# A change to a kernel

A Trainium2 kernel in raw Bass. Each change is traced through the code before it is run; then its result is given, and at the end why.

## The inputs

From the reference program:

~~~python
D_MODEL = 1024
BATCH = 1
SEQ = 512
DEPTH = 2
N_A_LAYERS = DEPTH // 2
N_B_LAYERS = DEPTH - N_A_LAYERS
D_FF = 2816
RMS_EPS = 1e-6
RWKV_HEAD_DIM = 64
RWKV_HEADS = D_MODEL // RWKV_HEAD_DIM
D_DECAY_LORA = 64
D_AAA_LORA = 64
D_MV_LORA = 32
D_GATE_LORA = 64
GN_EPS = 64e-5
DIL_GROUPS = ((128, 1), (512, 4), (2048, 16))
N_GROUPS = len(DIL_GROUPS)
ATTN_HEAD_DIM = 64
ATTN_HEADS = D_MODEL // ATTN_HEAD_DIM
Q_WIDTH = N_GROUPS * ATTN_HEADS * ATTN_HEAD_DIM
NEG_INF = -1e30
kernel_name = "rwkv7_yoco_dilated_macaron"
_drawn_inputs = setup_inputs
def setup_inputs(seed: int = 0) -> dict:
    key = jax.random.key(seed)
    ks = iter(jax.random.split(key, 40))
    f32 = jnp.float32
    D, F, NA, NB = D_MODEL, D_FF, N_A_LAYERS, N_B_LAYERS
    H, N = RWKV_HEADS, RWKV_HEAD_DIM
    def nrm(shape, scale):
        return jax.random.normal(next(ks), shape, f32) * scale
    def gain(shape):
        return 1.0 + nrm(shape, 0.02)
    def unif(shape, lo, hi):
        return jax.random.uniform(next(ks), shape, f32, lo, hi)
    return {
        "x": nrm((BATCH, SEQ, D), 1.0),
        "ffn_norm": gain((DEPTH, 2, D)),
        "ffn_w_in": nrm((DEPTH, 2, D, 2 * F), D ** -0.5),
        "ffn_w_out": nrm((DEPTH, 2, F, D), F ** -0.5),
        "mix_norm": gain((DEPTH, D)),
        "rwkv_mu": unif((NA, 6, D), 0.0, 1.0),
        "rwkv_w_rkv": nrm((NA, 3, D, D), D ** -0.5),
        "rwkv_w0": unif((NA, D), -5.0, -1.0),
        "rwkv_w1": nrm((NA, D, D_DECAY_LORA), D ** -0.5),
        "rwkv_w2": nrm((NA, D_DECAY_LORA, D), 0.1 * D_DECAY_LORA ** -0.5),
        "rwkv_a0": nrm((NA, D), 0.1),
        "rwkv_a1": nrm((NA, D, D_AAA_LORA), D ** -0.5),
        "rwkv_a2": nrm((NA, D_AAA_LORA, D), 0.5 * D_AAA_LORA ** -0.5),
        "rwkv_v0": 1.0 + nrm((NA - 1, D), 0.1),
        "rwkv_v1": nrm((NA - 1, D, D_MV_LORA), D ** -0.5),
        "rwkv_v2": nrm((NA - 1, D_MV_LORA, D), 0.5 * D_MV_LORA ** -0.5),
        "rwkv_g1": nrm((NA, D, D_GATE_LORA), D ** -0.5),
        "rwkv_g2": nrm((NA, D_GATE_LORA, D), D_GATE_LORA ** -0.5),
        "rwkv_k_k": 0.85 + nrm((NA, D), 0.05),
        "rwkv_k_a": 1.0 + nrm((NA, D), 0.05),
        "rwkv_r_k": nrm((NA, H, N), 0.1),
        "rwkv_ln_w": gain((NA, D)),
        "rwkv_ln_b": nrm((NA, D), 0.02),
        "rwkv_w_o": nrm((NA, D, D), D ** -0.5),
        "kv_norm": gain((D,)),
        "w_kv": nrm((D, 2 * Q_WIDTH), D ** -0.5),
        "k_norm": gain((N_GROUPS, ATTN_HEAD_DIM)),
        "attn_w_q": nrm((NB, D, Q_WIDTH), D ** -0.5),
        "q_norm": gain((NB, N_GROUPS, ATTN_HEAD_DIM)),
        "attn_w_o": nrm((NB, ATTN_HEADS * ATTN_HEAD_DIM, D), (ATTN_HEADS * ATTN_HEAD_DIM) ** -0.5),
    }
def setup_inputs(seed=0):
    import zlib
    import numpy as np
    out = dict(_drawn_inputs(seed))
    spreads = {}
    factors = {'ffn_norm': 3.323,
     'mix_norm': 2.884,
     'rwkv_w1': 8.0,
     'rwkv_w2': 8.0,
     'rwkv_k_k': 3.06,
     'rwkv_ln_w': 5.329,
     'rwkv_ln_b': 5.223,
     'kv_norm': 8.0,
     'k_norm': 8.0,
     'q_norm': 8.0}
    for name, (base, spread) in spreads.items():
        noise = np.random.default_rng([zlib.crc32(name.encode()), seed]).standard_normal(out[name].shape)
        drawn = base * np.exp(spread * noise) if base else spread * noise
        out[name] = __import__('jax').numpy.asarray(drawn.astype(out[name].dtype))
    for name, factor in factors.items():
        out[name] = (out[name] * factor).astype(out[name].dtype)
    return out
~~~

## The kernel

This version passes the check below. Parts that the changes do not touch are left out, as marked.

~~~python
from contextlib import ExitStack
import numpy as np
import concourse.bass as bass
from concourse import mybir
F32 = mybir.dt.float32
F32R = mybir.dt.float32r
ALU = mybir.AluOpType
ACT = mybir.ActivationFunctionType
AX = mybir.AxisListType
BF16 = mybir.dt.bfloat16
NEG = -1e30
P = 128
SLOTS = 4
# ... lines 14 to 25 stand in the diff
    _, T, D = x_in.shape
    KT = D // P
    FF = a["ffn_w_out"].shape[2]
    FT = FF // P
    TB = T // P
# ... lines 31 to 36 left out
    with ctx:
# ... lines 38 to 42 left out
        bank = [ctx.enter_context(nc.psum_tensor(f"bank{i}", [P, 512], F32)) for i in range(8)]
        def tensors(stack, **shapes):
            return [stack.enter_context(nc.sbuf_tensor(n, [P, *sh], dt)) for n, (sh, dt) in shapes.items()]
        CH, HD = 64, 64
        NC, UNITS = T // CH, 2 * TB
        x, w_hi, ident, ones, par, stat = tensors(
            ctx, x=((KT, T), F32), w_hi=((SLOTS, CHUNK), F32R), ident=((P,), F32), ones=((P,), F32),
            par=((232,), F32), stat=((4, 16), F32))
        with ExitStack() as c:
            am, inv_x, inv_g = tensors(c, am=((2, UNITS, 4 * P), F32), inv_x=((2, 4, P), F32), inv_g=((2, 4, P), F32))
# ... lines 53 to 55 left out
        with ExitStack() as c:
            xg_hi, xg_lo, hid_hi, hid_lo, gate, up = tensors(
                c, xg_hi=((KT, T), F32R), xg_lo=((KT, T), F32R), hid_hi=((FT, T), F32R), hid_lo=((FT, T), F32R),
                gate=((2, T), F32), up=((2, T), F32))
        with ExitStack() as c:
            x_rows, par_rows = tensors(c, x_rows=((TB, D), F32), par_rows=((2, P), F32))
        with ExitStack() as c:
            with ExitStack() as c1:
                h, mixed, mix_hi, mix_lo, lora1 = tensors(
                    c1, h=((KT, T + 1), F32), mixed=((4, T), F32), mix_hi=((4, T), F32R), mix_lo=((4, T), F32R),
# ... lines 66 to 78 stand in the diff
            k_all, r_all, v_all, lora_u, lora2 = tensors(
                c, k_all=((KT, T), F32), r_all=((KT, T), F32), v_all=((TB, D), F32), lora_u=((3, T), F32),
                lora2=((2, D), F32))
        NG = a["k_norm"].shape[0]
        HEADS = D // HD
        with ExitStack() as c:
# ... lines 85 to 91 left out
            _, q_all = tensors(c, xg_again=((2 * KT, T), F32), q_all=((KT, NG, T), F32))
# ... lines 93 to 122 left out
        for i, (name, _) in enumerate(vectors):
            PAR[name] = i * KT
        ROWS_A = P // KT
        def col(name, k):
            return par[:, PAR[name] + k:PAR[name] + k + 1]
        PAR_QK = len(vectors) * KT
# ... lines 129 to 144 left out
        work_done = sem("work_done")
        work_read = [sem(f"work_read{i}") for i in range(2)]
        EVENTS = dict(
            undecay=1, decay=1, kkr=1, sq=1, scan_p=NC, scan_r=NC, floor=1, inv=1, spread_pre=1, tk=1, kp=1, kka=1, bt=1,
            kt=1, ar=4, pend=1, rk=1, firstm=2, first=2, t=10, x=10, g=10, gs=10, u=10, us=10, z=NC, zs=NC, sa=NC, sas=NC,
            st=NC - 1, decayed=NC - 2, state=NC - 1, y=NC, ys=1, ysq=1, ginv=1, groot=1, spread_post=1, yl=1, biased=1,
            y_hi=1, y_lo=1)
# ... lines 152 to 159 left out
        w_landed = [[sem(f"w_landed{i}_{h}") for h in range(2)] for i in range(SLOTS)]
# ... lines 161 to 187 left out
        keys_landed = [[sem(f"keys_landed{i}_{g}") for g in range(3)] for i in range(2)]
        values_landed = [[sem(f"values_landed{i}_{g}") for g in range(3)] for i in range(2)]
# ... lines 190 to 202 left out
        def load_chunk(sp, c, halves, i=None, step=0):
            s = c % SLOTS
            if i is not None or c >= SLOTS:
                sp.wait_ge(w_lo_ready, plus(c - SLOTS + 1, i, step))
# ... lines 207 to 214 left out
        def split_hi(act, c, i=None, step=0):
            s = c % SLOTS
            for h in range(2):
                act.wait_ge(w_landed[s][h], plus((c // SLOTS + 1) * 16, i, step * 16 // SLOTS))
            if i is not None or c >= SLOTS:
                act.wait_ge(w_used, plus(c - SLOTS + 1, i, step))
            act.activation(w_hi[:, s, :], w_raw[:, s, :], ACT.Copy).then_inc(w_hi_ready, 1)
        def split_lo(pool, c, i=None, step=0):
            s = c % SLOTS
            pool.wait_ge(w_hi_ready, plus(c + 1, i, step))
            pool.tensor_tensor(w_lo[:, s, :], w_raw[:, s, :], w_hi[:, s, :].bitcast(F32),
                               ALU.subtract).then_inc(w_lo_ready, 1)
# ... lines 227 to 252 left out
        def update_dve(dve, ph):
# ... lines 254 to 263 left out
                dve.scalar_tensor_tensor(x[:, m], bank[m][:, :], ph["scale"], x[:, m],
                                         ALU.mult, ALU.add).then_inc(x_new, 1)
            def low(m):
                dve.wait_ge(xg_hi_ready, KT * p + m + 1)
                dve.scalar_tensor_tensor(xg_lo[:, m], x[:, m], col(ph["gain"], m), xg_hi[:, m].bitcast(F32),
                                         ALU.mult, ALU.subtract).then_inc(xg_lo_ready, 1)
# ... lines 270 to 288 left out
        def update_act(act, ph):
# ... lines 290 to 292 left out
            for m in range(KT):
                act.wait_ge(x_new, KT * u + m + 1)
                if p is not None:
                    act.activation(xg_hi[:, m], x[:, m], ACT.Copy, scale=col(ph["gain"], m)).then_inc(xg_hi_ready, 1)
                if st is not None:
                    if KT * st + m >= 2:
                        act.wait_ge(ssq_ready, KT * st + m - 1)
                    act.activation(square[:, m % 2], x[:, m], ACT.Square).then_inc(sq_ready, 1)
# ... lines 301 to 353 left out
        def ffn_act(act, ph):
            n, c0 = ph["n"], ph["c0"]
            base = ph["nth"] * FT
            def silus(t, i=None):
                for f in range(2):
                    act.wait_ge(gate_scaled, plus(base + t + f + 1, i, 4))
                    act.activation(gate[:, f], gate[:, f], ACT.Silu).then_inc(silu_done, 1)
                for f in range(2):
                    act.wait_ge(hid_done, plus(base + t + f + 1, i, 4))
                    act.activation(hid_hi[:, bass.ds(plus(t + f, i, 4), 1), :], up[:, f:f + 1, :],
                                   ACT.Copy).then_inc(hid_hi_ready, 1)
# ... lines 365 to 381 left out
        def ffn_dve(dve, ph):
            n, c0 = ph["n"], ph["c0"]
            base = ph["nth"] * FT
            def evacuate(t, half, i=None):
# ... lines 386 to 394 left out
                for f in range(2):
                    dve.wait_ge(silu_done, plus(base + t + f + 1, i, 4))
                    dve.wait_ge(up_scaled, plus(base + t + f + 1, i, 4))
                    dve.tensor_tensor(up[:, f], gate[:, f], up[:, f], ALU.mult).then_inc(hid_done, 1)
                for f in range(2):
                    dve.wait_ge(hid_hi_ready, plus(base + t + f + 1, i, 4))
                    tile = bass.ds(plus(t + f, i, 4), 1)
                    dve.tensor_tensor(hid_lo[:, tile, :], up[:, f:f + 1, :], hid_hi[:, tile, :].bitcast(F32),
                                      ALU.subtract).then_inc(hid_lo_ready, 1)
# ... lines 404 to 414 left out
        def ffn_pe(pe, ph):
# ... lines 416 to 450 left out
            def rows(c, k, order, start=False, stop=False, i=None):
# ... lines 452 to 468 left out
        def start_load(sp):
# ... lines 470 to 472 left out
            for i, v in enumerate((a["k_norm"], a["q_norm"][0])):
                row = PAR_QK - P + i * NG
                for half in range(2):
                    sp.dma_start(par_rows[row:row + NG, 1, half * HD:(half + 1) * HD], v).then_inc(par_landed, 16)
            for b in range(TB):
                sp.dma_start(x_rows[:, b, :], x_in[0, b * P:(b + 1) * P, :]).then_inc(x_landed[b], 16)
        def start_pool(pool):
            pool.memset(ident[:, :], 0.0).then_inc(id_zero, 1)
# ... lines 481 to 484 left out
        def start_pe(pe):
# ... lines 486 to 495 left out
            pe.transpose(bank[0][:, 0:P], par_rows[:, 0, :], ident[:, :]).then_inc(par_turned, 1)
            pe.transpose(bank[1][:, 0:rows_b], par_rows[0:rows_b, 1, :], ident[0:rows_b, 0:rows_b]).then_inc(par_turned, 1)
        def start_act(act):
            rows_b = PAR_EXT - P
            act.wait_ge(par_turned, 2)
            act.activation(par[:, 0:P], bank[0][:, 0:P], ACT.Copy).then_inc(par_ready, 1)
            act.activation(par[:, P:P + rows_b], bank[1][:, 0:rows_b], ACT.Copy).then_inc(par_ready, 1)
# ... lines 503 to 505 left out
        HD = 64
        PAIRS_H = D // P
        CH = 64
        NC = T // CH
        UNITS = 2 * TB
# ... lines 511 to 515 left out
        LEVELS = [1, 2, 4, 8, 16, 32]
# ... lines 517 to 523 left out
        def mix_act(act, n, c0):
# ... lines 525 to 530 left out
            act.activation(mixed[:, s], h[:, k, 0:T], ACT.Copy, scale=col(f"mu{j}", k)).then_inc(shift_scaled, 1)
# ... lines 532 to 536 left out
        def mix_hi_act(act, n, c0):
# ... lines 538 to 541 left out
            act.activation(mix_hi[:, s], mixed[:, s], ACT.Copy).then_inc(mix_hi_ready, 1)
        def mix_lo_dve(dve, n):
            s, t = n % RING, n - LORA_TILES
            dve.wait_ge(mix_hi_ready, t + 1)
            dve.tensor_tensor(mix_lo[:, s], mixed[:, s], mix_hi[:, s].bitcast(F32),
                              ALU.subtract).then_inc(mix_lo_ready, 1)
        def rwkv_load(sp, ph):
# ... lines 549 to 555 left out
            sp.dma_start(lora2[0:HD, 0], a["rwkv_w2"][0]).then_inc(lora_landed, 16)
            sp.dma_start(lora2[HD:P, 0], a["rwkv_a2"][0]).then_inc(lora_landed, 16)
            sp.dma_start(lora2[0:HD, 1], a["rwkv_g2"][0]).then_inc(lora_landed, 16)
# ... lines 559 to 581 left out
        def lora_act(act, j):
            act.wait_ge(mix_used, KT * (j + 1))
            act.wait_ge(lora_zero, 2)
            if j == 0:
                act.activation(lora_u[0:HD, 0], bank[0][0:HD, :], ACT.Tanh).then_inc(lora_ready, 1)
            elif j == 1:
                act.activation(lora_u[HD:P, 1], bank[1][HD:P, :], ACT.Copy).then_inc(lora_ready, 1)
            else:
                act.activation(lora_u[0:HD, 2], bank[2][0:HD, :], ACT.Sigmoid).then_inc(lora_ready, 1)
        def copy_projection(act, i, c0):
            for m in range(8):
# ... lines 593 to 600 left out
                act.activation(dst, bank[m][:, :], ACT.Copy).then_inc(projection_copied, 1)
        def rwkv_project_dve(dve, ph):
# ... lines 603 to 608 left out
            dve.memset(lora_u[:, :, :], 0.0).then_inc(lora_zero, 1)
            dve.memset(lora2[:, 1], 0.0).then_inc(lora_zero, 1)
# ... lines 611 to 620 left out
        def rwkv_project_pe(pe, ph):
# ... lines 622 to 633 left out
            for i in range(3):
                for k in range(KT):
# ... lines 636 to 639 left out
                    for m in range(8):
# ... lines 641 to 649 left out
                            last = products_turned(pe, bank[m][:, :], s, m % 2 * 512,
                                                   mix_hi[:, ms, m // 2 * P:m // 2 * P + P],
                                                   mix_lo[:, ms, m // 2 * P:m // 2 * P + P], k == 0, k == KT - 1)
                        if k == KT - 1 and m < 7:
# ... lines 654 to 670 stand in the diff
        def work_free(pe, q, w):
            n = work_at[q, w]
            if n >= 2:
                pe.wait_ge(work_read[n % 2], n // 2)
        def work_full(eng, q, w):
            if q >= 0:
                eng.wait_ge(work_done, work_at[q, w] + 1)
        def read_work(ins, q, w):
            ins.then_inc(work_read[work_at[q, w] % 2], 1)
        def after_read(eng, q, w):
            if q >= 0:
                n = work_at[q, w]
                eng.wait_ge(work_read[n % 2], n // 2 + 1)
        def need(eng, name, q, n=None):
            per = EVENTS[name]
            if q >= 0 and per * q + (per if n is None else n) > 0:
                eng.wait_ge(S[name], per * q + (per if n is None else n))
        def done(ins, name):
# ... lines 689 to 712 stand in the diff
                                    ident[:, :])
            last.then_inc(work_done, 1)
# ... lines 715 to 728 stand in the diff
            work_full(act, q, "za")
# ... lines 730 to 764 stand in the diff
            done(dve.tensor_scalar(kkr[:, :], k_all[:, q], col("rwkv_k_k", q), None, ALU.mult), "kkr")
            need(dve, "pend", q - 1)
            need(dve, "decay", q)
            for c in range(NC):
                done(dve.tensor_tensor_scan(pcum[:, c, 1:CH + 1], dec[:, c * CH:(c + 1) * CH], ones[:, 0:CH],
                                            1.0, ALU.mult, ALU.mult), "scan_p")
# ... lines 771 to 776 stand in the diff
            need(dve, "floor", q)
# ... lines 778 to 784 stand in the diff
            read_work(dve.tensor_tensor(kkr[:, :], kkr[:, :], work_bank(q, "inorm")[:, :], ALU.mult), q, "inorm")
            after_read(dve, q, "za")
            after_read(dve, q, "inorm")
# ... lines 788 to 792 left out
            for hh in range(2):
                done(dve.scalar_tensor_tensor(chunks(ar[:, q % 2, hh, 0]), pcum[:, :, 0:CH], head_mask[:, 2 + hh:3 + hh],
                                              chunks(kkr[:, :]), ALU.mult, ALU.mult), "ar")
                done(dve.scalar_tensor_tensor(chunks(ar[:, q % 2, hh, 1]), pcum[:, :, 1:CH + 1], head_mask[:, hh:hh + 1],
                                              chunks(r_all[:, q]), ALU.mult, ALU.mult), "ar")
# ... lines 798 to 803 stand in the diff
            work_full(dve, q, "bonus")
            after_read(dve, q, "turn_v")
            if q >= 2:
                need(dve, "biased", q - 2)
            read_work(dve.tensor_tensor(bonus_v[:, q % 2], work_bank(q, "bonus")[:, :], vt[:, :], ALU.mult), q, "bonus")
        def pre_pool(pool, q, _):
# ... lines 810 to 813 left out
            need(pool, "scan_r", q)
            need(pool, "kka", q)
            done(pool.tensor_tensor(bt[:, :], bt[:, :], kt[:, :], ALU.mult), "bt")
# ... lines 817 to 825 stand in the diff
                o = work_bank(q, f"unit{u}")
# ... lines 827 to 855 stand in the diff
                done(dve.tensor_tensor(inv_u[:, q % 2, us, :], am[:, q % 2, us, 0:P],
                                       level_mask[:, 0:1, :].to_broadcast([P, BATCH, P]), ALU.mult), "firstm")
# ... lines 858 to 898 stand in the diff
                need(pe, "us", q)
                after_read(pe, q, "turn_k")
                after_read(pe, q, "turn_b")
            if c > 0:
                need(pe, "state", q, c)
            for hh in range(2):
                u, dst = hh * TB + b, bank[4][rows, hh * HD:(hh + 1) * HD]
                if c > 0:
                    pe.matmul(dst, ar[:, q % 2, hh, 0, b * P + o:b * P + o + CH], state[:, c % 2, :], start=True, stop=False)
# ... lines 908 to 918 stand in the diff
                              v_all[rows, b, q * P + hh * HD:q * P + (hh + 1) * HD], start=True, stop=False)
                    if hh == 0:
                        need(pe, "sas", q, c + 1)
                    last = pe.matmul(bank[6][hh * HD:(hh + 1) * HD, 0:HD],
                                     btok[rows, q % 2, b * P + hh * HD:b * P + (hh + 1) * HD],
                                     sas[rows, hh * HD:(hh + 1) * HD], start=False, stop=True)
                done(last, "st")
            else:
                need(pe, "sas", q, c + 1)
            if c == 0:
                need(pe, "ys", q - 1)
            for hh in range(2):
                u, dst = hh * TB + b, bank[7][hh * HD:(hh + 1) * HD, c * CH:(c + 1) * CH]
                if c > 0:
                    pe.matmul(dst, state[:, c % 2, :], ar[:, q % 2, hh, 1, b * P + o:b * P + o + CH], start=True, stop=False)
                pe.matmul(dst, v_all[:, b, q * P + hh * HD:q * P + (hh + 1) * HD], am[:, q % 2, u, 384 + o:384 + o + CH],
                          start=c == 0, stop=False)
# ... lines 936 to 955 stand in the diff
            nxt = state[:, (c + 1) % 2, :]
            if c == 0:
                need(dve, "y", q - 1)
                need(dve, "pend", q)
# ... lines 960 to 998 stand in the diff
            after_read(dve, q, "var")
# ... lines 1000 to 1010 stand in the diff
            need(dve, "biased", q)
            work_full(dve, q, "gate")
            ins = dve.tensor_tensor(ys[:, :], ys[:, :], work_bank(q, "gate")[:, :], ALU.mult)
            read_work(ins, q, "gate")
# ... lines 1015 to 1023 stand in the diff
            def chain(ins):
                nonlocal count
                count += 1
# ... lines 1027 to 1052 left out
                chain(pool.memset(head_mask[half * HD:(half + 1) * HD, i:i + 1], value))
            chain(pool.memset(pcum[:, :, 0:1], 1.0))
            pool.memset(zs[:, :], 0.0).then_inc(masks_ready, 1)
        def rwkv_act(act, ph):
# ... lines 1057 to 1063 stand in the diff
        def rwkv_dve(dve, ph):
            rwkv_project_dve(dve, ph)
# ... lines 1066 to 1077 stand in the diff
            rwkv_project_pe(pe, ph)
            pe.wait_ge(projection_copied, 24)
            pe.wait_ge(masks_ready, 1)
            for kind, q, n in steps:
# ... lines 1082 to 1106 left out
        def qkv_source(kind, g, hf, j):
            w, first = (a["attn_w_q"][0], 0) if kind == "q" else (a["w_kv"], 0 if kind == "k" else NG * D)
# ... lines 1109 to 1118 left out
        def store_group(sp, ph, gi):
            kind, g, hf = ph["groups"][gi]
# ... lines 1121 to 1132 left out
        def banks_free(pe, ph, gi, b):
            if gi < 2:
                return
            kind, g, hf = ph["groups"][gi - 2]
# ... lines 1137 to 1175 left out
        def qkv_act(act, ph):
            act.wait_ge(root_ready, ph["stat"] + 1)
            for gi, (kind, g, hf) in enumerate(ph["groups"]):
# ... lines 1179 to 1183 left out
                if kind == "v":
# ... lines 1185 to 1187 left out
                    for b in range(0, TB, 2):
                        act.activation(stage[:, gi % 2, b], bank[4 * (gi % 2) + b][:, :], ACT.Copy,
                                       scale=rs_col(g, b)).then_inc(v_even, 1)
                    continue
                n = NORMED[kind, g, hf]
                for b in range(TB):
                    if n > 0:
                        act.wait_ge(group_turned, TB * (n - 1) + b + 1)
                    act.activation(raw[:, b], bank[4 * (gi % 2) + b][:, :], ACT.Copy,
                                   scale=rs_col(g, b)).then_inc(group_raw, 1)
                for b in range(TB):
# ... lines 1199 to 1201 left out
                    act.activation(raw_sq[:, b % 2], raw[:, b], ACT.Square).then_inc(group_squared, 1)
                act.wait_ge(group_inv, n + 1)
                act.activation(group_stat[:, 3, :], group_stat[:, 2, :], ACT.Sqrt).then_inc(group_root, 1)
                for b in range(0, TB, 2):
# ... lines 1206 to 1208 left out
                    act.activation(*group_place(kind, g, hf, gi, b), ACT.Copy, **gain_of(kind, g)).then_inc(staged_even, 1)
# ... lines 1210 to 1261 left out
        def qkv_pool(pool, ph):
# ... lines 1263 to 1267 left out
            steps = attn_mask_steps(pool)
            pool.wait_ge(x_new, KT * (ph["x"] + 1))
            for t in range(max(n, len(steps))):
                if t < n:
                    split_lo(pool, c + t)
                if t < len(steps):
                    if t < n:
                        pool.wait_ge(w_lo_ready, c + t + 1)
                    steps[t]().then_inc(attn_mask_step, 1)
# ... lines 1277 to 1279 left out
        def attn_mask_steps(pool):
            causal, band = masks_f[:, 0], masks_f[:, 1]
            res = [lambda: pool.memset(masks_f[:, :, :], 0.0),
# ... lines 1283 to 1426 left out
        def attn_act(act, ph):
            qkv_act(act, ph)
            for i in range(NU + 2):
# ... lines 1430 to 1439 left out
                if i >= 2:
                    q, f, hh = UNITS_A[i - 2]
                    if hh == 1:
# ... lines 1443 to 1447 left out
                        act.activation(dst, src, ACT.Copy).then_inc(u_copied[f], 1)
                if 1 <= i <= NU:
# ... lines 1450 to 1452 left out
                    act.activation(probs_t[:, (i - 1) % 2, 0:4], bank[4][:, :].rearrange("p (n t) -> p n t", t=P),
                                   ACT.Copy).then_inc(turn_read[0], 1)
# ... lines 1455 to 1457 left out
            for q in range(PAIRS_H):
                act.wait_ge(weighted, 3 * (q + 1))
                act.activation(o_hl[:, q, 0], q_all[:, q, 0], ACT.Copy).then_inc(o_hi_ready, 1)
# ... lines 1461 to 1463 left out
        def attn_dve(dve, ph):
# ... lines 1465 to 1503 left out
            dve.tensor_tensor(joint[:, 1], joint[:, 0], neg0, ALU.subtract).then_inc(merged, 1)
            dve.tensor_tensor(joint[:, 2], joint[:, 0], neg1, ALU.subtract).then_inc(merged, 1)
# ... lines 1506 to 1522 left out
            for q in range(PAIRS_H):
# ... lines 1524 to 1532 left out
                dve.tensor_tensor(o_hl[:, q, 1], q_all[:, q, 0], o_hl[:, q, 0].bitcast(F32),
                                  ALU.subtract).then_inc(o_lo_ready, 1)
# ... lines 1535 to 1595 left out
        def _(sp):
# ... lines 1597 to 1601 left out
        def _(pool):
# ... lines 1603 to 1608 left out
        def _(act):
# ... lines 1610 to 1617 left out
        def _(dve):
# ... lines 1619 to 1625 left out
        def _(pe):
# ... lines 1627 to 1644 left out
~~~

## The check

Each version is built for the chip and then run in the instruction-level simulator with its race detector on. The run must end, and the outputs must be finite and agree with the reference within bounds. A version can fail by a data race, a semaphore race, a deadlock, NaN or inf, wrong values, a read of memory that it has not written, or a refusal by the build. The simulator fills memory that was never written with NaN and refuses most reads of bytes that still belong to an earlier tile.

## Change 1, to the kernel above

~~~diff
--- before.py
+++ after.py
@@ -14,12 +14,29 @@
 LEAD = SLOTS - 1
 CHUNK = 1024
 KV_PHASE = 3
-MIXER_SMALL = 16960
+MIXER_SMALL = 17440
+def front_steps(q, levels):
+    res = [("zwza", q, 0), ("norm", q, 0), ("inorm", q, 0), ("bonus", q, 0), ("turn_bk", q, 0)]
+    res += [("units", q, u) for u in range(4)] + [("turn", q, 0)]
+    for l in range(1, levels):
+        res += [("lift", q, l), ("join", q, l)] + ([("flip", q, l)] if l < levels - 1 else [])
+    return res
+def back_steps(q, chunks):
+    res = []
+    for c in range(chunks):
+        res += [("z", q, c), ("sa", q, c), ("y", q, c)]
+    return res + [("mean", q, 0), ("var", q, 0), ("ivar", q, 0), ("gate", q, 0)]
 def rwkv_steps(pairs, levels, chunks):
-    steps = []
+    steps = front_steps(0, levels)
     for q in range(pairs):
-        steps += [("pre", q, 0), ("units", q, 0)] + [("level", q, l) for l in range(1, levels)]
-        steps += [("scan", q, c) for c in range(chunks)] + [("post", q, 0)]
+        back = back_steps(q, chunks)
+        front = front_steps(q + 1, levels) if q + 1 < pairs else []
+        given = 0
+        for i, step in enumerate(back):
+            steps.append(step)
+            upto = (i + 1) * len(front) // len(back)
+            steps += front[given:upto]
+            given = upto
     return steps
 def build(nc, a, out, lo=0, upto=99):
     x_in = a["x"]
@@ -66,13 +83,14 @@
                     lora1=((3, KT, HD), F32))
             with ExitStack() as c2:
                 (inv_u, ar, btok, ktok, pcum, dec, bt, kt, kkr, sqt, rk, vt, bonus_v, ys, spread_t, unit_mask, level_mask,
-                 head_ones, head_mean, head_mask, cst, pend, state, decayed, zs, sas) = tensors(
+                 head_ones, head_mean, head_mask, cst, pend, state, decayed, zs, sas, ysqt, spread_y) = tensors(
                     c2, inv_u=((2, UNITS, P), F32), ar=((2, 2, 2, T), F32), btok=((2, T), F32), ktok=((2, T), F32),
                     pcum=((NC, CH + 1), F32), dec=((T,), F32), bt=((T,), F32), kt=((T,), F32), kkr=((T,), F32),
                     sqt=((T,), F32), rk=((T,), F32), vt=((T,), F32), bonus_v=((2, T), F32), ys=((T,), F32),
                     spread_t=((8, HD), F32), unit_mask=((4 * P,), F32), level_mask=((6, P), F32), head_ones=((P,), F32),
                     head_mean=((P,), F32), head_mask=((4,), F32), cst=((6, 8), F32), pend=((2, NC), F32),
-                    state=((2, HD), F32), decayed=((HD,), F32), zs=((2 * HD,), F32), sas=((2 * HD,), F32))
+                    state=((2, HD), F32), decayed=((HD,), F32), zs=((2 * HD,), F32), sas=((2 * HD,), F32),
+                    ysqt=((T,), F32), spread_y=((8, HD), F32))
             tensors(c, both=((MIXER_SMALL,), F32))
             with ExitStack() as c3:
                 y_hi, y_lo = tensors(c3, y_hi=((KT, T), F32R), y_lo=((KT, T), F32R))
@@ -654,17 +672,13 @@
                             last.then_inc(projected, 1)
                     last.then_inc(w_used, 1)
         BATCH = 4
-        WORK_PRE = ["zw", "za", "norm", "inorm", "turn_b", "turn_k", "turn_v", "bonus"]
-        WORK_POST = ["mean", "var", "ivar", "gate"]
         steps = rwkv_steps(PAIRS_H, len(LEVELS), NC)
+        WORK = dict(zwza=["zw", "za"], norm=["norm"], inorm=["inorm"], bonus=["turn_v", "bonus"],
+                    turn_bk=["turn_b", "turn_k"], mean=["mean"], var=["var"], ivar=["ivar"], gate=["gate"])
         work_order = []
-        for kind, q, _ in steps:
-            if kind == "pre":
-                work_order += [(q, w) for w in WORK_PRE]
-            if kind == "units":
-                work_order += [(q, f"unit{u}") for u in range(UNITS)]
-            if kind == "post":
-                work_order += [(q, w) for w in WORK_POST]
+        for kind, q, n in steps:
+            names = [f"unit{2 * n}", f"unit{2 * n + 1}"] if kind == "units" else WORK.get(kind, [])
+            work_order += [(q, w) for w in names]
         work_at = {w: i for i, w in enumerate(work_order)}
         def work_bank(q, w):
             return bank[work_at[q, w] % 2]
@@ -689,24 +703,22 @@
             ins.then_inc(S[name], 1)
         def chunks(t):
             return t.rearrange("p (c t) -> p c t", t=CH)
-        def pre_pe(pe, q, _):
+        def zwza_pe(pe, q, _):
             for w, j in (("zw", 0), ("za", 1)):
                 work_free(pe, q, w)
                 pe.matmul(work_bank(q, w)[:, :], lora2[:, 0, q * P:(q + 1) * P], lora_u[:, j],
                           start=True, stop=True).then_inc(work_done, 1)
+        def norm_pe(pe, q, _):
             work_free(pe, q, "norm")
             need(pe, "sq", q)
             for b in range(TB):
                 last = pe.matmul(work_bank(q, "norm")[:, 2 * b:2 * b + 2], sqt[:, b * P:(b + 1) * P], head_mask[:, 0:2],
                                  start=True, stop=True)
             last.then_inc(work_done, 1)
-            spread_heads_pe(pe, q, "inorm", 1)
-            for w, t, e in (("turn_b", bt, "bt"), ("turn_k", kt, "kt")):
-                work_free(pe, q, w)
-                need(pe, e, q)
-                for b in range(TB):
-                    last = pe.transpose(work_bank(q, w)[:, b * P:(b + 1) * P], t[:, b * P:(b + 1) * P], ident[:, :])
-                last.then_inc(work_done, 1)
+        def inorm_pe(pe, q, _):
+            need(pe, "spread_pre", q)
+            spread_heads_pe(pe, q, "inorm", spread_t)
+        def bonus_pe(pe, q, _):
             work_free(pe, q, "turn_v")
             for b in range(TB):
                 last = pe.transpose(work_bank(q, "turn_v")[:, b * P:(b + 1) * P], v_all[:, b, q * P:(q + 1) * P],
@@ -715,14 +727,20 @@
             work_free(pe, q, "bonus")
             need(pe, "rk", q)
             pe.matmul(work_bank(q, "bonus")[:, :], head_ones[:, :], rk[:, :], start=True, stop=True).then_inc(work_done, 1)
-        def spread_heads_pe(pe, q, w, n):
+        def turn_bk_pe(pe, q, _):
+            for w, t, e in (("turn_b", bt, "bt"), ("turn_k", kt, "kt")):
+                work_free(pe, q, w)
+                need(pe, e, q)
+                for b in range(TB):
+                    last = pe.transpose(work_bank(q, w)[:, b * P:(b + 1) * P], t[:, b * P:(b + 1) * P], ident[:, :])
+                last.then_inc(work_done, 1)
+        def spread_heads_pe(pe, q, w, source):
             work_free(pe, q, w)
-            need(pe, ("spread_pre", "spread_post")[n - 1], q)
             for b in range(TB):
-                last = pe.matmul(work_bank(q, w)[:, b * P:(b + 1) * P], spread_t[:, 2 * b:2 * b + 2, :], ident[:, :],
+                last = pe.matmul(work_bank(q, w)[:, b * P:(b + 1) * P], source[:, 2 * b:2 * b + 2, :], ident[:, :],
                                  start=True, stop=True)
             last.then_inc(work_done, 1)
-        def pre_act(act, q, _):
+        def zwza_act(act, q, _):
             work_full(act, q, "zw")
             need(act, "scan_p", q - 1)
             read_work(act.activation(dec[:, :], work_bank(q, "zw")[:, :], ACT.Sigmoid, bias=col("rwkv_w0", q)), q, "zw")
@@ -730,35 +748,30 @@
             work_full(act, q - 1, f"unit{UNITS - 1}")
             read_work(act.activation(bt[:, :], work_bank(q, "za")[:, :], ACT.Sigmoid, bias=col("rwkv_a0", q)), q, "za")
             need(act, "kkr", q)
-            last_sq_use(act, q)
+            work_full(act, q - 1, "norm")
             done(act.activation(sqt[:, :], kkr[:, :], ACT.Square), "sq")
             after_read(act, q, "zw")
             done(act.activation(kt[:, :], dec[:, :], ACT.Exp, scale=DECAY), "undecay")
             need(act, "undecay", q)
             done(act.activation(dec[:, :], dec[:, :], ACT.Exp, scale=-DECAY), "decay")
+        def norm_act(act, q, _):
             work_full(act, q, "norm")
             need(act, "floor", q - 1)
             read_work(act.activation(cst[:, 0, :], work_bank(q, "norm")[:, 0:8], ACT.Sqrt), q, "norm")
+        def bonus_act(act, q, _):
+            after_read(act, q - 1, "bonus")
+            read_work_copy(act, q, "turn_v", vt[:, :])
+        def turn_bk_act(act, q, _):
             if q >= 2:
                 need(act, "st", q - 2)
             read_work_copy(act, q, "turn_b", btok[:, q % 2])
             read_work_copy(act, q, "turn_k", ktok[:, q % 2])
-            after_read(act, q - 1, "bonus")
-            read_work_copy(act, q, "turn_v", vt[:, :])
         def read_work_copy(act, q, w, dst):
             work_full(act, q, w)
             read_work(act.activation(dst, work_bank(q, w)[:, :], ACT.Copy), q, w)
-        def last_sq_use(act, q):
-            before = [w for w in work_order[:work_at[q, "norm"]] if w[1] in ("var", "norm")]
-            if before:
-                work_full(act, *before[-1])
-        def spread_source_dve(dve, q, row, n):
-            before = [w for w in work_order[:work_at[q, "inorm" if n == 1 else "ivar"]] if w[1] in ("inorm", "ivar")]
-            if before:
-                work_full(dve, *before[-1])
-            done(dve.tensor_copy(spread_t[:, :, :], cst[:, row, :].unsqueeze(2).to_broadcast([P, 8, HD])),
-                 ("spread_pre", "spread_post")[n - 1])
-        def pre_dve(dve, q, _):
+        def spread_source_dve(dve, source, row, name):
+            done(dve.tensor_copy(source[:, :, :], cst[:, row, :].unsqueeze(2).to_broadcast([P, 8, HD])), name)
+        def zwza_dve(dve, q, _):
             need(dve, "sq", q - 1)
             need(dve, "ar", q - 1)
             need(dve, "kka", q - 1)
@@ -771,6 +784,7 @@
             for c in range(NC):
                 done(dve.tensor_tensor_scan(kt[:, c * CH:(c + 1) * CH], kt[:, c * CH:(c + 1) * CH], ones[:, 0:CH],
                                             1.0, ALU.mult, ALU.mult), "scan_r")
+        def norm_dve(dve, q, _):
             after_read(dve, q, "norm")
             need(dve, "inv", q - 1)
             done(dve.tensor_scalar(cst[:, 1, :], cst[:, 0, :], 1e-12, None, ALU.max), "floor")
@@ -778,7 +792,9 @@
             need(dve, "spread_pre", q - 1)
             done(dve.reciprocal(cst[:, 2, :], cst[:, 1, :]), "inv")
             need(dve, "inv", q)
-            spread_source_dve(dve, q, 2, 1)
+            work_full(dve, q - 1, "inorm")
+            spread_source_dve(dve, spread_t, 2, "spread_pre")
+        def inorm_dve(dve, q, _):
             work_full(dve, q, "inorm")
             need(dve, "kkr", q)
             need(dve, "sq", q)
@@ -798,6 +814,7 @@
             if q >= 2:
                 need(dve, "state", q - 2)
             done(dve.tensor_copy(pend[:, q % 2, :], pcum[:, :, CH]), "pend")
+        def bonus_dve(dve, q, _):
             need(dve, "kp", q)
             done(dve.scalar_tensor_tensor(rk[:, :], r_all[:, q], col("rwkv_r_k", q), k_all[:, q],
                                           ALU.mult, ALU.mult), "rk")
@@ -817,9 +834,9 @@
             need(pool, "kp", q)
             need(pool, "bt", q)
             done(pool.tensor_tensor(kt[:, :], k_all[:, q], kt[:, :], ALU.mult), "kt")
-        def units_pe(pe, q, _):
+        def units_pe(pe, q, n):
             need(pe, "ar", q)
-            for u in range(UNITS):
+            for u in (2 * n, 2 * n + 1):
                 hh, b = u // TB, u % TB
                 blk = slice(b * P, (b + 1) * P)
                 work_free(pe, q, f"unit{u}")
@@ -827,29 +844,16 @@
                 rhs = ar[:, q % 2, hh, :, blk]
                 pe.matmul(o[:, 0:256], bt[:, blk], rhs, start=True, stop=True)
                 pe.matmul(o[:, 256:512], kt[:, blk], rhs, start=True, stop=True).then_inc(work_done, 1)
-            for v in range(2):
-                need(pe, "first", q, v + 1)
-                need(pe, "us", q - 1)
-                for u in range(BATCH):
-                    last = pe.transpose(bank[2 + v][:, u * P:(u + 1) * P], inv_u[:, q % 2, v * BATCH + u, :], ident[:, :])
-                done(last, "t")
-        def units_act(act, q, _):
-            for v in range(2):
-                turn_x_act(act, q, v, 0)
-        def turn_x_act(act, q, v, l):
-            need(act, "t", q, 2 * l + v + 1)
-            if l == 0:
-                need(act, "g", q - 1)
-            done(act.activation(inv_x[:, v], bank[2 + v][:, :].rearrange("p (u t) -> p u t", t=P), ACT.Copy), "x")
-        def units_dve(dve, q, _):
-            for u in range(UNITS):
+        def units_dve(dve, q, n):
+            for u in (2 * n, 2 * n + 1):
                 work_full(dve, q, f"unit{u}")
                 if u == 0:
                     need(dve, "y", q - 2)
                     need(dve, "us", q - 1)
                 read_work(dve.tensor_tensor(am[:, q % 2, u, :], work_bank(q, f"unit{u}")[:, :], unit_mask[:, :],
                                             ALU.mult), q, f"unit{u}")
-            for v in range(2):
+            if n % 2 == 1:
+                v = n // 2
                 us = slice(v * BATCH, (v + 1) * BATCH)
                 after_read(dve, q, f"unit{v * BATCH + BATCH - 1}")
                 after_read(dve, q, f"unit{v * BATCH + BATCH - 2}")
@@ -858,41 +862,52 @@
                 need(dve, "firstm", q, v + 1)
                 done(dve.tensor_tensor(inv_u[:, q % 2, us, :], inv_u[:, q % 2, us, :],
                                        ident[:, :].unsqueeze(1).to_broadcast([P, BATCH, P]), ALU.add), "first")
-        def level_pe(pe, q, l):
+        def turn_pe_units(pe, q, _):
+            for v in range(2):
+                need(pe, "first", q, v + 1)
+                need(pe, "us", q - 1)
+                for u in range(BATCH):
+                    last = pe.transpose(bank[2 + v][:, u * P:(u + 1) * P], inv_u[:, q % 2, v * BATCH + u, :], ident[:, :])
+                done(last, "t")
+        def turn_act_units(act, q, l):
+            for v in range(2):
+                need(act, "t", q, 2 * l + v + 1)
+                if l == 0:
+                    need(act, "g", q - 1)
+                done(act.activation(inv_x[:, v], bank[2 + v][:, :].rearrange("p (u t) -> p u t", t=P), ACT.Copy), "x")
+        def lift_pe(pe, q, l):
             for v in range(2):
                 need(pe, "x", q, 2 * (l - 1) + v + 1)
                 for u in range(BATCH):
                     last = pe.matmul(bank[2 + v][:, u * P:(u + 1) * P], am[:, q % 2, v * BATCH + u, 0:P],
                                      inv_x[:, v, u, :], start=True, stop=True)
                 done(last, "g")
+        def lift_dve(dve, q, l):
+            for v in range(2):
+                need(dve, "g", q, 2 * (l - 1) + v + 1)
+                done(dve.tensor_tensor(inv_g[:, v], bank[2 + v][:, :].rearrange("p (u t) -> p u t", t=P),
+                                       level_mask[:, l:l + 1, :].to_broadcast([P, BATCH, P]), ALU.mult), "gs")
+        def join_pe(pe, q, l):
             for v in range(2):
                 need(pe, "gs", q, 2 * (l - 1) + v + 1)
                 for u in range(BATCH):
                     last = pe.matmul(bank[2 + v][:, u * P:(u + 1) * P], inv_g[:, v, u, :],
                                      inv_u[:, q % 2, v * BATCH + u, :], start=True, stop=True)
                 done(last, "u")
-            if l < len(LEVELS) - 1:
-                for v in range(2):
-                    need(pe, "us", q, 2 * (l - 1) + v + 1)
-                    for u in range(BATCH):
-                        last = pe.transpose(bank[2 + v][:, u * P:(u + 1) * P], inv_u[:, q % 2, v * BATCH + u, :],
-                                            ident[:, :])
-                    done(last, "t")
-        def level_act(act, q, l):
-            if l < len(LEVELS) - 1:
-                for v in range(2):
-                    turn_x_act(act, q, v, l)
-        def level_dve(dve, q, l):
-            for v in range(2):
-                need(dve, "g", q, 2 * (l - 1) + v + 1)
-                done(dve.tensor_tensor(inv_g[:, v], bank[2 + v][:, :].rearrange("p (u t) -> p u t", t=P),
-                                       level_mask[:, l:l + 1, :].to_broadcast([P, BATCH, P]), ALU.mult), "gs")
+        def join_dve(dve, q, l):
             for v in range(2):
                 us = slice(v * BATCH, (v + 1) * BATCH)
                 need(dve, "u", q, 2 * (l - 1) + v + 1)
                 done(dve.tensor_tensor(inv_u[:, q % 2, us, :], inv_u[:, q % 2, us, :],
                                        bank[2 + v][:, :].rearrange("p (u t) -> p u t", t=P), ALU.add), "us")
-        def scan_pe(pe, q, c):
+        def flip_pe(pe, q, l):
+            for v in range(2):
+                need(pe, "us", q, 2 * (l - 1) + v + 1)
+                for u in range(BATCH):
+                    last = pe.transpose(bank[2 + v][:, u * P:(u + 1) * P], inv_u[:, q % 2, v * BATCH + u, :],
+                                        ident[:, :])
+                done(last, "t")
+        def z_pe(pe, q, c):
             b, o = c // 2, c % 2 * CH
             rows = slice(o, o + CH)
             if c == 0:
@@ -908,11 +923,31 @@
                 last = pe.matmul(dst, am[:, q % 2, u, 256 + o:256 + o + CH],
                                  v_all[:, b, q * P + hh * HD:q * P + (hh + 1) * HD], start=c == 0, stop=True)
             done(last, "z")
+        def z_act(act, q, c):
+            rows = slice(c % 2 * CH, c % 2 * CH + CH)
+            need(act, "z", q, c + 1)
+            done(act.activation(zs[rows, :], bank[4][rows, 0:2 * HD], ACT.Copy), "zs")
+        def z_dve(dve, q, c):
+            if 0 < c < NC - 1:
+                need(dve, "state", q, c)
+                done(dve.tensor_scalar(decayed[:, :], state[:, c % 2, :], pend[:, q % 2, c:c + 1], None, ALU.mult),
+                     "decayed")
+        def sa_pe(pe, q, c):
+            b, o = c // 2, c % 2 * CH
+            rows = slice(o, o + CH)
             need(pe, "zs", q, c + 1)
             for hh in range(2):
                 last = pe.matmul(bank[5][rows, hh * HD:(hh + 1) * HD], inv_u[:, q % 2, hh * TB + b, rows],
                                  zs[:, hh * HD:(hh + 1) * HD], start=True, stop=True)
             done(last, "sa")
+        def sa_act(act, q, c):
+            rows = slice(c % 2 * CH, c % 2 * CH + CH)
+            need(act, "sa", q, c + 1)
+            need(act, "y", q, c - 1)
+            done(act.activation(sas[rows, :], bank[5][rows, 0:2 * HD], ACT.Copy), "sas")
+        def y_pe(pe, q, c):
+            b, o = c // 2, c % 2 * CH
+            rows = slice(o, o + CH)
             if c < NC - 1:
                 for hh in range(2):
                     pe.matmul(bank[6][hh * HD:(hh + 1) * HD, 0:HD], ktok[rows, q % 2, b * P + hh * HD:b * P + (hh + 1) * HD],
@@ -936,20 +971,11 @@
                 last = pe.matmul(dst, sas[rows, hh * HD:(hh + 1) * HD], am[rows, q % 2, u, 128 + o:128 + o + CH],
                                  start=False, stop=True)
             done(last, "y")
-        def scan_act(act, q, c):
-            rows = slice(c % 2 * CH, c % 2 * CH + CH)
-            need(act, "z", q, c + 1)
-            done(act.activation(zs[rows, :], bank[4][rows, 0:2 * HD], ACT.Copy), "zs")
-            need(act, "sa", q, c + 1)
-            need(act, "y", q, c - 1)
-            done(act.activation(sas[rows, :], bank[5][rows, 0:2 * HD], ACT.Copy), "sas")
-        def scan_dve(dve, q, c):
+        def y_dve(dve, q, c):
             if c == NC - 1:
                 return
             p_end = pend[:, q % 2, c:c + 1]
             if c > 0:
-                need(dve, "state", q, c)
-                done(dve.tensor_scalar(decayed[:, :], state[:, c % 2, :], p_end, None, ALU.mult), "decayed")
                 need(dve, "decayed", q, c)
             need(dve, "st", q, c + 1)
             need(dve, "y", q, c)
@@ -960,39 +986,32 @@
                 done(dve.tensor_scalar(nxt, bank[6][:, 0:HD], p_end, None, ALU.mult), "state")
             else:
                 done(dve.scalar_tensor_tensor(nxt, bank[6][:, 0:HD], p_end, decayed[:, :], ALU.mult, ALU.add), "state")
-        def post_pe(pe, q, _):
+        def mean_pe(pe, q, _):
             work_free(pe, q, "mean")
             need(pe, "ys", q)
             pe.matmul(work_bank(q, "mean")[:, :], head_mean[:, :], ys[:, :], start=True, stop=True).then_inc(work_done, 1)
+        def mean_act(act, q, _):
+            need(act, "y", q)
+            need(act, "y_lo", q - 1)
+            done(act.activation(ys[:, :], bank[7][:, :], ACT.Copy), "ys")
+        def mean_dve(dve, q, _):
+            work_full(dve, q, "mean")
+            read_work(dve.tensor_tensor(ys[:, :], ys[:, :], work_bank(q, "mean")[:, :], ALU.subtract), q, "mean")
+        def var_pe(pe, q, _):
             work_free(pe, q, "var")
             need(pe, "ysq", q)
             for b in range(TB):
-                last = pe.matmul(work_bank(q, "var")[:, 2 * b:2 * b + 2], sqt[:, b * P:(b + 1) * P], head_mask[:, 0:2],
+                last = pe.matmul(work_bank(q, "var")[:, 2 * b:2 * b + 2], ysqt[:, b * P:(b + 1) * P], head_mask[:, 0:2],
                                  start=True, stop=True)
             last.then_inc(work_done, 1)
-            spread_heads_pe(pe, q, "ivar", 2)
-            work_free(pe, q, "gate")
-            pe.matmul(work_bank(q, "gate")[:, :], lora2[:, 1, q * P:(q + 1) * P], lora_u[:, 2],
-                      start=True, stop=True).then_inc(work_done, 1)
-        def post_act(act, q, _):
-            need(act, "y", q)
-            need(act, "y_lo", q - 1)
-            done(act.activation(ys[:, :], bank[7][:, :], ACT.Copy), "ys")
+        def var_act(act, q, _):
             after_read(act, q, "mean")
-            before = [w for w in work_order[:work_at[q, "var"]] if w[1] in ("var", "norm")]
-            work_full(act, *before[-1])
-            done(act.activation(sqt[:, :], ys[:, :], ACT.Square), "ysq")
+            work_full(act, q - 1, "var")
+            done(act.activation(ysqt[:, :], ys[:, :], ACT.Square), "ysq")
             need(act, "ginv", q)
             need(act, "spread_post", q - 1)
             done(act.activation(cst[:, 5, :], cst[:, 4, :], ACT.Sqrt), "groot")
-            after_read(act, q, "ivar")
-            done(act.activation(ys[:, :], ys[:, :], ACT.Identity, bias=col("rwkv_ln_b", q), scale=col("rwkv_ln_w", q)), "yl")
-            after_read(act, q, "gate")
-            need(act, "rk", q)
-            done(act.activation(y_hi[:, q], ys[:, :], ACT.Copy), "y_hi")
-        def post_dve(dve, q, _):
-            work_full(dve, q, "mean")
-            read_work(dve.tensor_tensor(ys[:, :], ys[:, :], work_bank(q, "mean")[:, :], ALU.subtract), q, "mean")
+        def var_dve(dve, q, _):
             work_full(dve, q, "var")
             need(dve, "ginv", q - 1)
             read_work(dve.tensor_scalar(cst[:, 3, :], work_bank(q, "var")[:, 0:8], 1.0 / HD, GN_EPS, ALU.mult, ALU.add), q, "var")
@@ -1000,11 +1019,28 @@
             need(dve, "groot", q - 1)
             done(dve.reciprocal(cst[:, 4, :], cst[:, 3, :]), "ginv")
             need(dve, "groot", q)
-            spread_source_dve(dve, q, 5, 2)
+            work_full(dve, q - 1, "ivar")
+            spread_source_dve(dve, spread_y, 5, "spread_post")
+        def ivar_pe(pe, q, _):
+            need(pe, "spread_post", q)
+            spread_heads_pe(pe, q, "ivar", spread_y)
+        def ivar_act(act, q, _):
+            after_read(act, q, "ivar")
+            done(act.activation(ys[:, :], ys[:, :], ACT.Identity, bias=col("rwkv_ln_b", q), scale=col("rwkv_ln_w", q)), "yl")
+        def ivar_dve(dve, q, _):
             work_full(dve, q, "ivar")
             after_read(dve, q, "mean")
             need(dve, "ysq", q)
             read_work(dve.tensor_tensor(ys[:, :], ys[:, :], work_bank(q, "ivar")[:, :], ALU.mult), q, "ivar")
+        def gate_pe(pe, q, _):
+            work_free(pe, q, "gate")
+            pe.matmul(work_bank(q, "gate")[:, :], lora2[:, 1, q * P:(q + 1) * P], lora_u[:, 2],
+                      start=True, stop=True).then_inc(work_done, 1)
+        def gate_act(act, q, _):
+            after_read(act, q, "gate")
+            need(act, "rk", q)
+            done(act.activation(y_hi[:, q], ys[:, :], ACT.Copy), "y_hi")
+        def gate_dve(dve, q, _):
             need(dve, "yl", q)
             after_read(dve, q, "bonus")
             done(dve.tensor_tensor(ys[:, :], ys[:, :], bonus_v[:, q % 2], ALU.add), "biased")
@@ -1015,9 +1051,15 @@
             after_read(dve, q, "gate")
             need(dve, "y_hi", q)
             done(dve.tensor_tensor(y_lo[:, q], ys[:, :], y_hi[:, q].bitcast(F32), ALU.subtract), "y_lo")
-        STEP_PE = dict(pre=pre_pe, units=units_pe, level=level_pe, scan=scan_pe, post=post_pe)
-        STEP_ACT = dict(pre=pre_act, units=units_act, level=level_act, scan=scan_act, post=post_act)
-        STEP_DVE = dict(pre=pre_dve, units=units_dve, level=level_dve, scan=scan_dve, post=post_dve)
+        def no_step(engine, q, n):
+            pass
+        STEP_PE = dict(zwza=zwza_pe, norm=norm_pe, inorm=inorm_pe, bonus=bonus_pe, turn_bk=turn_bk_pe, units=units_pe,
+                       turn=turn_pe_units, lift=lift_pe, join=join_pe, flip=flip_pe, z=z_pe, sa=sa_pe, y=y_pe,
+                       mean=mean_pe, var=var_pe, ivar=ivar_pe, gate=gate_pe)
+        STEP_ACT = dict(zwza=zwza_act, norm=norm_act, bonus=bonus_act, turn_bk=turn_bk_act, turn=turn_act_units,
+                        flip=turn_act_units, z=z_act, sa=sa_act, mean=mean_act, var=var_act, ivar=ivar_act, gate=gate_act)
+        STEP_DVE = dict(zwza=zwza_dve, norm=norm_dve, inorm=inorm_dve, bonus=bonus_dve, units=units_dve, lift=lift_dve,
+                        join=join_dve, z=z_dve, y=y_dve, mean=mean_dve, var=var_dve, ivar=ivar_dve, gate=gate_dve)
         def pool_masks(pool):
             pool.wait_ge(projection_copied, 24)
             count = 0
@@ -1057,7 +1099,7 @@
             rwkv_project_act(act, ph)
             act.wait_ge(masks_ready, 1)
             for kind, q, n in steps:
-                STEP_ACT[kind](act, q, n)
+                STEP_ACT.get(kind, no_step)(act, q, n)
             for t in range(LEAD):
                 split_hi(act, ph["c0"] + 3 * KT + t)
             split_hi_run(act, ph["c0"] + 3 * KT + LEAD, min(KT, CHUNKS - ph["c0"] - 3 * KT - LEAD))
@@ -1066,12 +1108,12 @@
             dve.wait_ge(projection_copied, 24)
             dve.wait_ge(masks_ready, 1)
             for kind, q, n in steps:
-                STEP_DVE[kind](dve, q, n)
+                STEP_DVE.get(kind, no_step)(dve, q, n)
         def rwkv_pool(pool, ph):
             split_lo_run(pool, ph["c0"] + LEAD, 3 * KT - LEAD)
             pool_masks(pool)
             for kind, q, n in steps:
-                if kind == "pre":
+                if kind == "zwza":
                     pre_pool(pool, q, n)
             split_lo_run(pool, ph["c0"] + 3 * KT, min(KT + LEAD, CHUNKS - ph["c0"] - 3 * KT))
         def rwkv_pe(pe, ph):
~~~

### Trace

1. The diff, hunk by hunk.
 - `MIXER_SMALL` 16960 to 17440; `front_steps`/`back_steps` interleave the front of pair q+1 into the back of pair q.
 - New tensors `ysqt` (512 floats) and `spread_y` (8·64 = 512 floats).
 - `WORK` maps steps to work names; `work_order` follows the new steps; the work banks are 0 and 1.
 - pre, units, level, scan and post are split per engine; turn_v and bonus now precede turn_b and turn_k; `last_sq_use` goes.
 - `sqt` and `spread_t` serve only the front, `ysqt` and `spread_y` only the back.
 - `decayed` moves from the y step to `z_dve`.
 - Dispatch uses `.get(kind, no_step)`; the pool is keyed on "zwza".

2. Space. The list with the new names, in floats: inv_u 2·8·128 = 2048, ar 4096, btok 1024, ktok 1024, pcum 8·65 = 520, dec, bt, kt, kkr, sqt, rk, vt 7·512 = 3584, bonus_v 1024, ys 512, spread_t 512, unit_mask 512, level_mask 768, head_ones 128, head_mean 128, head_mask 4, cst 48, pend 16, state 128, decayed 64, zs 128, sas 128: 16396. With ysqt and spread_y: 17420. `MIXER_SMALL` is 17440, so the list fits inside `both`. The old 16396 stood under 16960, a slack of 564; the slack is now 20. Rounding per tensor: head_mask is 16 bytes; every other size is a multiple of 32 bytes (pcum 2080, cst 192, pend 64). Padding head_mask to 32 or 64 bytes costs at most 12 floats, which fits. The growth of `both` is 480 floats, 1920 bytes. Whether the partition holds it depends on `x` (16 KiB), `w_hi` (16 KiB), w_raw and w_lo, am (2·8·512·4 = 32 KiB), inv_x and inv_g (4 KiB each), k_all, r_all, v_all (16 KiB each), lora_u 6 KiB, lora2 8 KiB, both about 68 KiB. Without w_raw and w_lo these sum to about 202 KiB if the first am block stands apart, and the aliasing lies partly in unprinted lines. The sum cannot be formed: with `am` stacked separately and w_raw and w_lo elsewhere, the printed code does not decide. The `ExitStack` of am closes before the next one opens, so am aliases other blocks.

3. Step order. NC = 8, LEVELS has 6. `front`: 5 + 4 + 1 + (2·5 + 4) = 24 steps. `back`: 24 + 4 = 28. After back step i, front steps up to (i+1)·24//28 are given: i=0 gives 0, i=1 gives 1 (zwza after sa 0), i=27 gives 24. Every front step of q+1 is emitted before z(q+1, 0).

4. Work banks. `work_at` numbers are in step order, PE issues in step order, and PE's wait at n is `work_read[n % 2] >= n // 2`. Does each engine read in an order that lets PE's waits be counted? `work_read` of one parity is incremented by ACT and DVE both. Item n is written only after item n−2 was read, so the increments of one parity are chained through PE. Two reads of one parity cannot be outstanding together. Within `bonus`, turn_v then bonus; in `turn_bk`, b then k; in `zwza`, zw then za: the code issues them in WORK order. This count closes.

5. Does the new order of bonus before turn_bk starve anything? `bonus_pe` waits "rk" from `bonus_dve`, which needs "kp" of `pre_pool`, and `after_read` turn_v from `bonus_act`. `bonus_act` waits `after_read(q-1, "bonus")`, a previous front. `turn_bk_pe` needs bt and kt from the pool, which waits scan_r from DVE step zwza, "tk" and the read of "inorm" from DVE step inorm, and its own kka and kp. All earlier in order.

6. Deadlock across engines, first front: `zwza_act` needs "kkr", issued by `zwza_dve`; DVE's scan needs "decay". `zwza_dve` for q=1 opens with `sq`, `ar`, `kka` of q=0, all done in front 0. `zwza_act` for q=1 needs `work_full(q-1, "unit7")`, done. `inv` needs `spread_pre`, made in order. The pool's `pre_pool` q follows bt's ACT write; its unprinted lines 810 to 813 cannot be judged.

7. The z-sa-y chain. `y_pe` c writes `st` in bank 6; `y_dve` writes state and `need y q c`. `z_dve` c: `need state q, c`, then `decayed` from `state[:, c % 2]`. The write of `decayed` at c follows the read by state(c−1) on the same engine, and state ≥ 8-scale count c orders it. Counts: `decayed` is 6 per pair (c = 1..6), `state` 7 per pair (c = 0..6). `need(dve, "decayed", q, c)` for c is correct: c increments by then. But `y_dve` c = 0 still holds `need(dve, "pend", q)`, which `z_dve` at c ≥ 1 follows.

8. `state` across pairs. `z_dve` at c=1 of pair q reads `state[:, 1]`, awaited. `y_dve` at c=0 waits `y` of q−1. Then `decayed` of pair q, c=1, follows state(q−1, 6), same counter and awaited through state(q, 1). Closed.

9. The `sqt` change. `zwza_act` writes `sqt` after `work_full(q-1, "norm")`, the last PE read of it. `inorm_dve` or others reading sqt: only norm_pe is printed. `ysqt`: written after `work_full(q-1, "var")`; its reader is `var_pe`. `spread_t` is rewritten after `work_full(q-1, "inorm")`, `spread_y` after `work_full(q-1, "ivar")`. Closed by those lines. `work_full` tests `q >= 0`, so q−1 = −1 is never looked up for `work_at`; in `after_read` the lookup also sits under the test.

10. Double-buffered buffers. Front q+1 writes `am[(q+1)%2]` while back q reads `am[q%2]`. `units_dve` waits `y` of q−2, where q is the front's own number: for front q+1, y of q−1, complete. `inv_u[(q+1)%2]` rewritten: its last reader is sa of q−1; y(q−1) complete implies it. `ar[(q+1)%2]`: read by z and y of q−1; lines 788 to 792 hold its waits and are left out, but they precede `ar` and are unchanged. `btok`, `ktok`: `need st q-2`, 7 events, and sas reads of btok are in the same group. `pend[q%2]`: `need state q-2`. `z_dve`'s `decayed` reads of pend(q−2) precede that state. `bonus_v[q%2]`: `need biased q-2`. Closed.

11. Buffers with one copy that both halves touch. `cst` rows 0 to 2 belong to the front, 3 to 5 to the back. `head_mask` is constant. `bt`, `kt` are read by units PE and rewritten at zwza of the next pair under `unit7` `work_full`; but kt? It is written by `undecay` on ACT after the same wait on the same queue. `dec` waits `scan_p` q−1. `kkr` waits for ar, sq, kka of q−1. `rk` is written in `bonus_dve`.

12. `rk` and `gate_act`. It holds `need(act, "rk", q)`, satisfied early. Does `rk` of q+1 overwrite before bonus(q) on PE read it? In `bonus_dve`, printed lines between "rk" and `work_full(dve, q, "bonus")` show no wait of their own, but `inorm_dve` of q+1 waits `work_full` inorm q+1, a higher `work_done` than bonus q. Closed. `vt` waits `after_read(q-1, "bonus")`.

13. `pcum` of q+1: `zwza_dve` waits `pend` of q, and ar of q. The back reads only `pend`. Closed.

14. PSUM banks 2 and 3 serve the inverse, 4 to 7 the back. Front q+1's transposes come after `us` of q. `turn_act_units` l=0 waits `g` of q−1. Per-bank exclusion within a pair: `lift_pe` v waits `x` of v; `join_pe` waits `gs`; `flip_pe` waits `us`. Bank 7: `y_pe` c=0 waits `ys` of q−1. Bank 4 and 5: can `z_pe` at c write bank 4 while ACT reads the earlier chunk's rows? The two chunks use alternate 64-row halves; chunk c's rows were read by zs(c−2), implied by `zs` of c−1 through sa. Bank 4 rows 0-63 and 64-127 are different quadrants. For z(c+1), zs(c) was awaited by sa(c) anyway. Bank 5: sa(c+1) after y_pe(c) awaited sas(c).

15. z at c=0 of q+1 begins with `us` of q+1, `turn_k`, `turn_b` reads. It rewrites bank 4 rows 0-63 after sas(q). `zs` for q+1, c=0, rows 0-63: last read by sa(q, 7), whose PE reading all of `zs[:, ...]` must finish; `z_act` waits "z", issued on PE after sa(q, 7), and matmuls complete in program order. `sas` waits `need y q c-1`; for c=0 that gives 8q, all y of q−1. Closed.

16. `ys` is written by `mean_act` after `y_lo` q−1. `mean_pe`, `var_act` (`after_read mean`), `ivar_dve`, `ivar_act`, `gate_dve` (`yl`), follow in sequence. `var_act` has `need ginv` and then ACT `groot`; `var_dve` waits `groot`. No cycle. But ACT order: `var_act` blocks until DVE `ginv`, and DVE's intervening front steps precede it in the shared order. The steps on all queues share one order, and each wait refers to the same or an earlier step, which rules out a cycle.

17. Within-step waits: `norm_act`'s `floor` of q−1 and `norm_dve` agree. `flip` passes l to `turn_act_units`: `t` count 2l+v+1; t totals 10, u 10, x 10. Turn gives 2, flips l=1..4 give 8: 10. Matches EVENTS.

18. `bonus` order on the work bank: `mean`, `var` interleave with bonus of another pair only by the shared order, and no engine reads it out of order. `first_mm` in work banks: every matmul there is start=True and closed, so cleared bits cost nothing.

19. Weighing. The riskiest new access is `am`/`inv_u` of pair q+1 written during the scan of pair q, closed by `need(dve, "y", q - 2)`; the moved `decayed` is closed by `need(dve, "state", q, c)`. The tight place is the 20 floats of slack in `both`. The unprinted pool lines 810 to 813 are the remaining doubt. The forecast is that the check is met.

Verdict before the run: it passes the check (chance of passing: 77 in 100).

### Result

The version passed the check. It also gave the right result on a Trainium2 chip.

## Why change 1 passed

A near version read memory that it had not written, or went out of bounds:

~~~text
RuntimeError: Attempt to read data for sbuf tensor y_hi (id: 63) accessed memory that's potentially conflicting with
  - spread_y (line 62, 
~~~

From that version to this one:

~~~diff
--- before.py
+++ after.py
@@ -15,5 +15,5 @@
 CHUNK = 1024
 KV_PHASE = 3
-MIXER_SMALL = 17056
+MIXER_SMALL = 17440
 def front_steps(q, levels):
     res = [("zwza", q, 0), ("norm", q, 0), ("inorm", q, 0), ("bonus", q, 0), ("turn_bk", q, 0)]
~~~

The place most easily broken is `MIXER_SMALL`. The tensors named under `c2` are given back when that stack closes. `tensors(c, both=((MIXER_SMALL,), F32))` then appears to reserve the same bytes, so that `y_hi` and `y_lo`, allocated after it, lie beyond them. The printed sizes before the change add up to 16396 floats, which 16960 covered with 564 to spare. `ysqt` and `spread_y` add 512 each, giving 17420; 17440 covers that with 20 floats left.

The near version held 17056, 364 floats short. By the plain sums `spread_y`, the last name in the list, occupies floats 16908 to 17420, so at least its final 364 floats (1456 bytes) fell in the space after `both`, where `y_hi` starts. The message names exactly that pair: a read of `y_hi` that conflicts with `spread_y`. `y_hi` of an earlier pair must survive while `spread_y` is refilled for later pairs, so the overlap is live.

The deciding rule comes from the code, with the message confirming it: `MIXER_SMALL` must be at least the sum of the `c2` list.

The interleaving is held by waits such as `need(dve, "y", q - 2)` before `am` is rewritten, and by the separate `ysqt` and `spread_y`, which let front and back overlap.

The trace in hindsight. The forecast was right. Step 2 decided it: 16396 before, 17420 after, 17440 reserved, 20 to spare; the recount agrees. At least three steps hold a false statement. Step 15 says of `need y q c-1` that "for c=0 that gives 8q, all y of q−1"; with n = -1 and 8 events per pair the wait is for 8q − 1, which covers chunk 6 of the previous pair. That suffices, because chunk 6 is the last reader of rows 0 to 63 of `sas`, the rows rewritten. Step 7 speaks of an "8-scale" count for `state`; `EVENTS` gives `state=NC - 1`, 7 per pair, as the same step says further on, so the wait is for 7q + c. Step 16 says that each wait refers to the same or an earlier step; that does not hold for the Pool queue, where `pre_pool` is dispatched at `zwza` and by step 5's own account waits for events of the later `inorm` step. The run ended, so no cycle came of it. Step 10 rested on left-out lines for `ar`, and step 6 left lines 810 to 813 unjudged. The result settles the partition total that step 2 could not form, and the doubt about those pool lines, for this run.

To carry over. When tensors are added to a block whose space is reserved by a hand-kept constant, add up the whole list in elements of the constant's size, with the rounding per tensor, and compare it with that constant, since a shortfall lands in the tensors allocated after it.
